# A change to a kernel

A Trainium2 kernel in raw Bass. Each change is traced through the code before it is run; then its result is given, and at the end why.

## The inputs

From the reference program:

~~~python
D_MODEL = 1024
BATCH = 1
SEQ = 512
DEPTH = 2
MIX_WIDTH = D_MODEL
HEAD_DIM = 64
N_HEADS_DIFF = MIX_WIDTH // (4 * HEAD_DIM)
N_HEADS_FOX = MIX_WIDTH // (2 * HEAD_DIM)
DIFF_WIDTH = N_HEADS_DIFF * 2 * HEAD_DIM
FOX_WIDTH = N_HEADS_FOX * HEAD_DIM
IN_WIDTH = 3 * DIFF_WIDTH + 3 * FOX_WIDTH + N_HEADS_FOX
ROT_DIM = HEAD_DIM // 4
ROPE_THETA = 500000.0
Q_BLOCK = 128
D_FF = ((8 * D_MODEL // 3 + 255) // 256) * 256
EPS = 1e-6
NEG_INF = -1e30
DEPTH_2 = 1
M_HEADS = 4
M_HEAD_DIM = 128
M_WIDTH = M_HEADS * M_HEAD_DIM
M_CHUNK = 128
CONV_WIDTH = 4
N_HEADS = 8
N_KV_GROUPS = 2
N_REP = N_HEADS // N_KV_GROUPS
N_HEAD_DIM = 64
N_WIDTH = N_HEADS * N_HEAD_DIM
N_KV_WIDTH = N_KV_GROUPS * N_HEAD_DIM
CMP_BLOCK = 32
CMP_STRIDE = 16
CMP_HIDDEN = 2 * N_HEAD_DIM
SEL_BLOCK = 64
SEL_TOPK = 16
WINDOW = 512
NSA_Q_BLOCK = 64
REL_BUCKETS = 32
REL_MAX_DIST = 1024
N_BRANCH = 2
BRANCH_WIDTH = 512
D_FF_2 = -(-8 * D_MODEL // (3 * 256)) * 256
RMS_EPS = 1e-6
BIG = 1e9
def setup_inputs(seed=0):
    out = dict(first_inputs(seed))
    for name, value in second_inputs(seed + 1).items():
        if name != "x":
            out[name + "_2"] = value
    return out
def setup_inputs(seed=0):
    import zlib
    import numpy as np
    out = dict(_drawn_inputs(seed))
    spreads = {}
    factors = {'g_norm_mix_2': 8.0,
     'b_in_2': 6.618,
     'g_mlstm_head_2': 32.5,
     'pe_cmp_2': 7.815,
     'rel_bias_2': 3.209,
     'g_norm_ffn_2': 7.515,
     'g_final_2': 8.137}
    for name, (base, spread) in spreads.items():
        noise = np.random.default_rng([zlib.crc32(name.encode()), seed]).standard_normal(out[name].shape)
        drawn = base * np.exp(spread * noise) if base else spread * noise
        out[name] = __import__('jax').numpy.asarray(drawn.astype(out[name].dtype))
    for name, factor in factors.items():
        out[name] = (out[name] * factor).astype(out[name].dtype)
    return out
~~~

## The kernel

This version passes the check below. Parts that the changes do not touch are left out, as marked.

~~~python
from contextlib import ExitStack
from dataclasses import dataclass
import math
import numpy as np
import concourse.bass as bass
from concourse import mybir
F32 = mybir.dt.float32
F32R = mybir.dt.float32r
BF16 = mybir.dt.bfloat16
I32 = mybir.dt.int32
ALU = mybir.AluOpType
ACT = mybir.ActivationFunctionType
AX = mybir.AxisListType.X
P = 128
D = 1024
T = 512
NT = T // P
# ... lines 18 to 21 left out
HD = 64
# ... lines 23 to 27 left out
N_DIFF, N_FOX = 4, 8
C_MQ, C_MK, C_MV, C_MO, C_IF, C_NQ, C_NKV, C_NG, C_MERGE = 0, 512, 1024, 1536, 2048, 2056, 2568, 3336, 3360
MH = 4
NH, NG_, NR = 8, 2, 4
CMP_BLOCK, CMP_STRIDE = 32, 16
NCMP = (T - CMP_BLOCK) // CMP_STRIDE + 1
# ... lines 34 to 36 left out
RAW_SLOTS = 4
PAIR_SLOTS = 3
SLAB = 1024
# ... lines 40 to 50 left out
K_ID, K_ROT, K_TRI, K_MASK, K_FREQ, K_HOT = 0, 128, 256, 768, 896, 897
NCONST = 897
# ... lines 53 to 95 left out
        self.e, self.done, self.n, self.at, self.final, self.passed = engine, done, 0, {}, final, {}
    def tick(self, *names):
        self.n += 1
        for name in names:
            self.at[name] = self.n
        return 1
# ... lines 102 to 106 left out
    def wait_ge(self, semaphore, value):
        if value and value > self.passed.get(semaphore.name, 0):
            self.passed[semaphore.name] = value
            self.e.wait_ge(semaphore, value)
# ... lines 111 to 114 left out
        self.turn, self.last, self.before = dict.fromkeys(self.groups, 0), {}, []
# ... lines 116 to 122 left out
        self.last[at] = use
# ... lines 124 to 127 left out
    def leave(self, lane, *names):
        for name in names:
            self.left[self.of[name]] = (lane.done, lane.n)
# ... lines 131 to 134 left out
def program(nc, a, out):
    ctx = ExitStack()
    with ctx:
# ... lines 138 to 141 left out
        X = sb("x_residual", [P, NT, D])
# ... lines 143 to 145 left out
        ARENA = sb("arena", [P, ARENA_WORDS])
# ... lines 147 to 152 left out
        RAW = [sb(f"weights{i}", [P, SLAB]) for i in range(RAW_SLOTS)]
# ... lines 154 to 157 left out
        CST = sb("shape_consts", [P, NCONST])
        VC = sb("vector_columns", [P, NVEC])
        PEC = sb("position_columns", [P, 2 * CMP_BLOCK])
# ... lines 161 to 164 left out
        DIAG = sb("diag_rstd", [P, NT, P])
# ... lines 166 to 171 left out
        JUNK = sb("junk", [P, T])
        NEGC = sb("neg_decay", [8, T])
# ... lines 174 to 180 left out
        IDENT = CST[:, K_ID:K_ID + P]
        TRI = CST[:, K_TRI:K_TRI + T]
        MASK = CST[:, K_MASK:K_MASK + P]
        def arena(at, *shape):
            n = int(np.prod(shape))
            assert at + n <= ARENA_WORDS
            v = ARENA[:, at:at + n]
            if len(shape) == 2:
                return v.rearrange("p (a b) -> p a b", a=shape[0])
            if len(shape) == 3:
                return v.rearrange("p (a b c) -> p a b c", a=shape[0], b=shape[1])
            return v
        pe_done, act_done, dve_done, pool_done = (sem(f"{n}_done") for n in ("pe", "act", "dve", "pool"))
        weights_in = [sem(f"weights{i}_arrival") for i in range(RAW_SLOTS)]
# ... lines 195 to 203 left out
        ROWS, PER = arena(0, P), arena(128, P)
        REVB = BVR[0:NH, 0:REV]
        BFG = NLAM[:, 8:12]
        QA, KA, QB, KB = (arena(2048 * i, 4, T) for i in range(4))
        V = arena(8192, NT, D)
        FG, FGT = arena(12288, 2, T)[0:N_FOX], arena(13312, NT * N_FOX)
        ROPE = [DIAG[:, :, :].rearrange("p t n -> p (t n)"), RTMP[:, :]]
        TURN = [arena(15360 + 512 * i, T) for i in range(3)]
        SILU = [arena(11264 + 512 * i, T) for i in range(2)]
        FULL = [arena(12288 + 512 * i, T) for i in range(2)]
        ATTN_E = [arena(12288 + 512 * i, T) for i in range(6)] + [arena(16384, T), JUNK[:, :]]
        TOK_WORDS = TOK[:, :, :].rearrange("p a b -> p (a b)")
        ATTN_P = [arena(15360, 2, 2, 256), TOK_WORDS[:, 2048:4096].rearrange("p (h j q) -> p h j q", h=2, j=4)]
        DIFF_OUT = [TOK_WORDS[:, 512 * h:512 * h + 512] for h in range(N_DIFF)]
        SQUARES, RSTD = GROW[:, 0:512], GROW[:, 512:1024]
        QK = arena(0, 8, T)
        VA = arena(4096, NT, MH, P + 1)
        SO = arena(6160, MH, T)
        KTOK = arena(8208, NT, MH, P)
        RM = arena(10256, NT, T)
        HH = TOK_WORDS[:, 0:NT * MH * (P + 1)].rearrange("p (c h e) -> p c h e", c=NT, h=MH)
        DG = TOK_WORDS[:, 2048:4096].rearrange("p (c h e) -> p c h e", c=NT, h=MH)
        CONV_IN = [arena(12304 + 516 * i, 516) for i in range(2)]
        CONV_ACC = [arena(13336 + 512 * i, T) for i in range(2)]
        VW = [arena(12304 + 129 * i, P + 1) for i in range(2)]
        CST8 = arena(12562, MH, P + 1)
        PM = [arena(13078 + 128 * i, P) for i in range(3)]
        PTM = [arena(13462 + 128 * i, P) for i in range(3)]
        O1 = [arena(13846 + 129 * i, P + 1) for i in range(2)]
# ... lines 233 to 239 left out
        NM2, SI, EM, WK, DC = (SM[:, 292 + 16 * i:308 + 16 * i] for i in range(5))
        DEN, SSM, FAC = SM[:, 372:388], SM[:, 388:404], SM[:, 404:420]
        KC, VCM, KS = (TOK_WORDS[:, at:at + T] for at in (2064, 2576, 3088))
        NQ = arena(0, 4, T)
# ... lines 244 to 251 stand in the diff
        W2K = W2C[:, 0:2, :].rearrange("p a d -> p (a d)")
        MERGE_G = [TOK[:, 3, i * 512:i * 512 + 512] for i in range(2)]
        FIRST = [COS[:, :], SIN[:, :], GROW[:, 0:512], GROW[:, 512:1024], TOK[:, 2, 0:512], TOK[:, 2, 512:1024],
                 DIAG[:, :, :].rearrange("p t n -> p (t n)"), RTMP[:, :]]
# ... lines 256 to 259 left out
        def plan_features(name, w, c0, width, kt=ND):
            for s in range(0, width, P):
                plan.append(((*name, c0 + s), kt, P, True,
                             [(slice(0, P), slice(0, P), w[0:kt * P, c0 + s:c0 + s + P].rearrange("(k p) c -> p k c", p=P))]))
        def plan_pieces(name, w, columns):
            pieces, at = [], 0
            for c0, c1 in columns:
                pieces.append((slice(0, P), slice(at, at + c1 - c0), w[:, c0:c1].rearrange("(k p) c -> p k c", p=P)))
                at += c1 - c0
            plan.append((name, ND, P, True, pieces))
        def plan_tokens(name, w, columns, kt, k_start=0):
            width = sum(c1 - c0 for c0, c1 in columns)
            step = SLAB // width
            for k in range(0, kt, step):
                n, pieces, at = min(step, kt - k), [], 0
                for c0, c1 in columns:
                    pieces.append((slice(0, P), slice(at, at + c1 - c0),
# ... lines 277 to 286 left out
        for layer in range(LAYERS):
# ... lines 288 to 293 left out
            for _, c, m in FILL:
# ... lines 295 to 303 left out
        for i in range(NT * MH):
            if i in MLSTM_GATE_AT:
                plan_features(("M", "merge", 0), w, C_MERGE + MLSTM_GATE_AT[i] * P, P)
            if i in (3, 7, 11):
                plan_features(("M", "kv"), w, C_NKV + P * (i // 4), P)
        for m in range(4):
            plan_pieces(("M", "nq", m), w, [(C_NQ + HD * m, C_NQ + HD * (m + 1)),
                                            (C_NQ + 256 + HD * m, C_NQ + 256 + HD * (m + 1))])
        plan_features(("M", "kv"), w, C_NKV + 512, P)
        plan_tokens(("M", "nv"), w, [(C_NKV + 384, C_NKV + 512), (C_NKV + 640, C_NKV + 768)], ND)
        def plan_branch(n, d):
            if n == 0:
                plan_features(("M", "branch", n), a["w_branch_2"][0, n], d * P, P, 4)
            else:
                plan.append((("M", "branch", n, d * P), 4, P, True,
                             [(slice(HD * g, HD * (g + 1)), slice(0, P),
                               a["w_branch_2"][0, n][256 * g:256 * (g + 1), d * P:(d + 1) * P].rearrange("(k p) c -> p k c", p=HD))
# ... lines 321 to 329 stand in the diff
            if what == "gate":
                plan_features(("M", "merge", 0), w, C_MERGE + d * P, P)
            else:
                plan_branch(0, d)
        for d in range(ND):
# ... lines 335 to 339 left out
        SLAB_AT = {name: i for i, (name, *_) in enumerate(plan)}
        assert len(SLAB_AT) == len(plan)
        arrived, pair_use, split_slabs = [], [], []
        for i, (_, kt, width, split, pieces) in enumerate(plan):
            earlier = arrived[i - RAW_SLOTS] if i >= RAW_SLOTS else 0
# ... lines 345 to 348 left out
        def raw_view(i):
            _, kt, width, _, _ = plan[i]
            return RAW[i % RAW_SLOTS][:, 0:kt * width]
        def pair_view(i, which):
            _, kt, width, _, _ = plan[i]
            return PAIRS[pair_use[i] % PAIR_SLOTS][:, which, 0:kt * width]
        def hi_lo(v, *index):
            return v[(slice(None), 0) + index], v[(slice(None), 1) + index]
        @dataclass
        class Step:
# ... lines 359 to 363 left out
            maps: list
            turned: list
            before: object
            bias: list = None
# ... lines 368 to 385 left out
        halves = [slice(HD * j, HD * (j + 1)) for j in range(2)]
# ... lines 387 to 451 left out
        STEPS["M"] = nsa_steps()
        BIAS_LAST = {}
        for s, (steps, _) in STEPS.items():
# ... lines 455 to 478 left out
        def emit(engines, counted):
# ... lines 480 to 497 left out
            def tensor_program():
# ... lines 499 to 501 left out
                def bank(name, group=None):
                    use = banks.take(name, group or cycle[0])
                    pe.wait_ge(*banks.vacant(use))
                    return PSUM[banks.at[use]]
                def slab(name):
                    i = taken[0]
                    assert plan[i][0] == name, (plan[i][0], name)
                    taken[0] += 1
                    _, kt, width, split, _ = plan[i]
                    if not split:
                        return i, None, None
                    pe.wait_ge(dve.done, dve["split", i])
                    hi, lo = (pair_view(i, which).rearrange("p (k c) -> p k c", k=kt) for which in range(2))
                    return i, hi, lo
                def matmuls(out_ap, pairs):
                    for j, (l, r) in enumerate(pairs):
                        last = e.matmul(out_ap, l, r, start=(j == 0), stop=(j == len(pairs) - 1))
# ... lines 519 to 527 left out
                def feature_tile(name, source, kt=ND):
# ... lines 529 to 535 left out
                    matmuls3(out_ap[:, tokens], [((hi[:, k, :], lo[:, k, :]), hi_lo(source, k, tokens)) for k in range(kt)]
                             ).then_inc(done, tick(name, ("used", i)))
                def token_tiles(name, width, source, kt, ready=None, tail=1):
# ... lines 539 to 541 left out
                    for group in [[k0] for k0 in starts[:-tail]] + [starts[-tail:]]:
                        slabs = [slab((*name, k0)) for k0 in group]
                        for t in range(NT):
# ... lines 545 to 547 left out
                            for (i, hi, lo), k0 in zip(slabs, group):
                                for k in range(k0, min(k0 + step, kt)):
# ... lines 550 to 555 left out
                                    last = e.matmul(outs[t][:, 0:width], sh, wh, start=False, stop=(k == kt - 1))
                                if t == NT - 1 or k == kt - 1:
                                    last.then_inc(done, tick(*([(*name, t)] if k == kt - 1 else []),
                                                             *([("used", i)] if t == NT - 1 else [])))
                def turn_norm(s, begin):
                    for t in range(NT):
                        for k0 in (0, 4):
                            out_ap = bank((s, "turn", t, k0))
                            pe.wait_ge(dve.done, dve[s, "diag", t])
                            for k in range(4):
                                last = e.matmul(out_ap[:, k * P:(k + 1) * P], X[:, t, (k0 + k) * P:(k0 + k + 1) * P], DIAG[:, t, :],
                                                start=True, stop=True)
                            last.then_inc(done, tick((s, "turn", t, k0)))
# ... lines 569 to 574 left out
                def scores(u):
                    outs = [bank((*u.name, "s", j)) for j in range(2)]
                    for j, (l, r) in enumerate(u.maps):
                        last = e.matmul(outs[j][:, 0:u.w], l, r, start=True, stop=u.kind == "nsa")
                        if u.kind == "nsa":
                            last.then_inc(done, tick((*u.name, "s", j)))
# ... lines 581 to 584 left out
                def turn_weights(u, rows):
                    for j in range(1 if u.kind == "diff" else 2):
# ... lines 587 to 594 left out
                        for c, n in CHUNKS(u):
                            last = e.transpose(out_ap[0:n, at + c:at + c + P], rows[j][:, c:c + n], IDENT)
                        if j == 1 or not u.joint:
                            last.then_inc(done, tick((*u.name, "turned", 0 if u.joint else j)))
                def weigh_values(g):
# ... lines 600 to 603 left out
                    for u in g.steps:
                        for j in range(len(u.turned)):
                            lane = dve if turned_by_vector(u, j) else act
                            pe.wait_ge(lane.done, lane[*u.name, "pt", j])
                    for r, c0, c1, l, moving, start, stop in g.products:
                        last = e.matmul(out_ap[r, c0:c1], l, moving, start=start, stop=stop)
                    last.then_inc(done, tick(g.name))
# ... lines 611 to 635 left out
                e.transpose(bank("columns")[:, 0:NVEC], ROWS[0:NVEC, :], CST[0:NVEC, 0:NVEC]).then_inc(done, tick("columns"))
                e.transpose(bank("positions")[:, 0:64], PER[0:64, :], CST[0:64, 0:64]).then_inc(done, tick("positions"))
# ... lines 638 to 641 left out
                for layer in range(LAYERS):
# ... lines 643 to 656 left out
                    for t in range(NT):
                        last = e.transpose(out_ap[:, N_FOX * t:N_FOX * (t + 1)], NEGC[:, t * P:(t + 1) * P], CST[0:N_FOX, 0:N_FOX])
                    last.then_inc(done, tick((s, "logs")))
# ... lines 660 to 662 left out
                    for t in range(NT):
                        last = e.matmul(out_ap[0:N_FOX, t * P:T], FGT[:, N_FOX * t:N_FOX * (t + 1)], TRI[:, 0:T - t * P],
                                        start=(t == 0), stop=(t == NT - 1))
                    last.then_inc(done, tick((s, "sums")))
# ... lines 667 to 699 left out
                feature_tile(("M", "gates"), HT)
                for m in range(8):
                    feature_tile(("M", "mqk", C_MQ + m * P), HT)
                out_ap = bank(("M", "gates turned"))
                pe.wait_ge(dve.done, dve["M", "gates"])
                for t in range(NT):
                    last = e.transpose(out_ap[:, 32 * t:32 * t + 32], JUNK[0:32, t * P:(t + 1) * P], CST[0:32, 0:32])
                last.then_inc(done, tick(("M", "gates turned")))
                token_tiles(("M", "mv"), 512, HT, ND)
# ... lines 709 to 713 left out
                    feature_tile(("M", "mo", C_MO + m * P), HT)
# ... lines 715 to 719 left out
                for c in range(NT):
                    out_ap = bank(("M", "keys", c))
                    for h in range(MH):
                        last = e.transpose(out_ap[:, h * P:(h + 1) * P], QK[:, 4 + h, c * P:(c + 1) * P], IDENT)
                    last.then_inc(done, tick(("M", "keys", c)))
                for i in range(NT * MH + 2):
# ... lines 726 to 732 left out
                    if 1 <= i <= NT * MH:
                        out_ap = bank(("M", "turned", i - 1))
                        pe.wait_ge(dve.done, dve["M", "weights", i - 1])
                        e.transpose(out_ap[:, 0:P], PM[(i - 1) % 3], IDENT).then_inc(done, tick(("M", "turned", i - 1)))
# ... lines 737 to 745 left out
                    if i < NT * MH and c < NT - 1:
                        out_ap = bank(("M", "outer", i))
                        pe.wait_ge(dve.done, dve["M", "vw", i])
                        lane = dve if c % 2 == 0 else act
                        pe.wait_ge(lane.done, lane["M", "keys", c])
                        e.matmul(out_ap[:, 0:P + 1], KTOK[:, c, h, :], VW[i % 2], start=True, stop=True
                                 ).then_inc(done, tick(("M", "outer", i)))
                    if i in MLSTM_GATE_AT:
                        feature_tile(("M", "merge", 0, C_MERGE + MLSTM_GATE_AT[i] * P), HT)
                    if i in (3, 7, 11):
                        feature_tile(("M", "kv", C_NKV + P * (i // 4)), HT)
                for m in range(4):
                    feature_tile(("M", "nq", m), HT)
                for h in range(MH):
                    out_ap = bank(("M", "h turned", h))
                    pe.wait_ge(dve.done, dve["M", "normed", NT - 1])
                    for c in range(NT):
                        last = e.transpose(out_ap[:, c * P:(c + 1) * P], HH[:, c, h, 0:P], IDENT)
                    last.then_inc(done, tick(("M", "h turned", h)))
                feature_tile(("M", "kv", C_NKV + P * 4), HT)
                token_tiles(("M", "nv"), 256, HT, ND)
                def branch(n, d, y):
                    pe.wait_ge(dve.done, dve["M", "ym", MH - 1] if n == 0 else dve["M", "yn lo", NR - 1])
# ... lines 769 to 790 stand in the diff
                    out_ap = bank(("M", "vc", g))
                    e.matmul(out_ap[0:NCMP, 0:HD], HIDT[:, 1, 32 * g:32 * g + NCMP], W2C[:, 2, :], start=True, stop=True
                             ).then_inc(done, tick(("M", "vc", g)))
                def ready(u):
                    if u.p == 0 and u.t == 0:
                        pe.wait_ge(dve.done, dve["M", "compressed"])
                        pe.wait_ge(act.done, act["M", "kv", 1])
                        pe.wait_ge(dve.done, dve["M", "kv", 4])
                def fill(at):
                    if at in GATE_AT:
                        feature_tile(("M", "merge", 0, C_MERGE + GATE_AT[at] * P), HT)
# ... lines 802 to 805 left out
                    feature_tile(("M", "merge", 1, C_MERGE + D + d * P), HT)
                    branch(1, d, YNT)
                for half in range(2):
                    token_tiles(("M", "out", half), 512, MIX, ND, lambda k, t: pe.wait_ge(dve.done, dve["M", "mix", k]), 1 + half)
                turn_norm("ffn2", [("M", "gate", 0), ("M", "up", 0)])
                feed_forward("M")
            def vector_program():
                e, done, tick = dve.e, dve.done, dve.tick
                split_to = [0]
                def settle():
                    dve.wait_ge(done, dve.n)
# ... lines 817 to 826 left out
                def full(name):
                    dve.wait_ge(pe.done, pe[name])
                    return banks[name]
                def diag(s, t):
# ... lines 831 to 833 left out
                    e.tensor_scalar(DIAG[:, t, :], IDENT, NST[:, 4 + t:5 + t], None, ALU.mult).then_inc(done, tick((s, "diag", t)))
# ... lines 835 to 860 left out
                def attend(s, rows, fill):
# ... lines 862 to 864 left out
                    for i in range(n + LAG):
                        if i < n:
                            u, st = steps[i], STATS[i % 16]
                            for j in range(2):
# ... lines 869 to 872 left out
                                else:
# ... lines 874 to 877 left out
                                    e.tensor_tensor_reduce(row(i, j)[:, 0:u.w], bank[:, 0:u.w], u.bias[j](BIAS[use % 4]), -1.0, u.floor,
                                                           ALU.add, ALU.min, st[:, j:j + 1]).then_inc(done, tick((*u.name, "max", j)))
# ... lines 880 to 898 left out
                        if 3 <= i <= n + 2:
                            u = steps[i - 3]
                            for j in range(len(u.turned)):
                                if turned_by_vector(u, j):
# ... lines 903 to 905 left out
                                    e.tensor_copy(u.turned[j], turned_bank(u, bank)).then_inc(done, tick((*u.name, "pt", j)))
                                    banks.leave(dve, (*u.name, "turned", j))
                        if 1 <= i <= n and steps[i - 1].kind == "diff":
# ... lines 909 to 911 left out
                            e.scalar_tensor_tensor(row(i - 1, 0)[:, 0:u.w], row(i - 1, 1)[:, 0:u.w], st[:, 6:7], row(i - 1, 0)[:, 0:u.w],
                                                   ALU.mult, ALU.add).then_inc(done, tick((*u.name, "mixed")))
# ... lines 914 to 917 left out
                                out_hi, out_lo, name = YNT[:, 0, g.tile, :], YNT[:, 1, g.tile, :], ("M", "yn lo", g.tile)
# ... lines 919 to 921 left out
                            if s != "M" and g.tile < N_DIFF:
# ... lines 923 to 927 left out
                def weigh_rows(s, half, t, added):
# ... lines 929 to 932 left out
                    if added:
                        y = TOK[:, t, cols]
                        dve.wait_ge(act.done, act[s, "kept", half, t] if t % 2 else 0)
                        e.tensor_tensor(y, bank[:, :], y, ALU.add).then_inc(done, tick((s, "added", half, t)))
# ... lines 937 to 967 left out
                def add_to_x(name, t, half):
                    bank = full((*name, t))
                    dst = X[:, t, half * 512:half * 512 + 512]
                    e.tensor_tensor(dst, bank[:, :], dst, ALU.add).then_inc(done, tick((name, "x", t)))
                    banks.leave(dve, (*name, t))
                def log_sigmoid(dst, src, tmp, name):
                    settle()
                    e.tensor_scalar(dst, src, 0.0, None, ALU.min).then_inc(done, tick())
                    e.scalar_tensor_tensor(tmp, src, -1.0, src, ALU.mult, ALU.max).then_inc(done, tick((*name, "size")))
# ... lines 977 to 982 left out
                e.tensor_copy(IDB[:, :], IDENT).then_inc(done, tick())
# ... lines 984 to 988 left out
                e.tensor_scalar(ang, ang, CST[:, K_FREQ:K_FREQ + 1], None, ALU.mult).then_inc(done, tick())
                for quarter, arg, name in ((0.0, arena(9728, T), "sin angle"), (0.25, arena(11264, T), "cos angle")):
                    settle()
                    e.tensor_scalar(whole, ang, 1.0 / (2 * math.pi), quarter, ALU.mult, ALU.add).then_inc(done, tick())
                    for shift in (12582912.0, -12582912.0):
                        settle()
                        e.tensor_scalar(whole, whole, shift, None, ALU.add).then_inc(done, tick())
                    src = ang
                    for c in (6.28125, 0.0019350051879882812, 3.019916050561733e-07):
                        settle()
                        e.scalar_tensor_tensor(arg, whole, -c, src, ALU.mult, ALU.add).then_inc(done, tick())
                        src = arg
                    settle()
                    e.tensor_scalar(arg, arg, quarter * 2 * math.pi, 3.1415925, ALU.add, ALU.min).then_inc(done, tick())
# ... lines 1003 to 1008 left out
                e.tensor_copy(PEC[:, :], full("positions")[:, 0:64]).then_inc(done, tick("positions"))
# ... lines 1010 to 1031 left out
                for layer in range(LAYERS):
# ... lines 1033 to 1043 left out
                    def crossed(c, m):
# ... lines 1045 to 1049 left out
                        e.tensor_tensor(dst[:, m, :], dst[:, m, :], tmp, ALU.add).then_inc(done, tick((s, "qk", c, m)))
# ... lines 1051 to 1125 left out
                e.tensor_copy(JUNK[0:32, :], full(("M", "gates"))[0:32, :]).then_inc(done, tick(("M", "gates")))
                banks.leave(dve, ("M", "gates"))
                for m in range(8):
# ... lines 1129 to 1140 left out
                    for j in range(1, CONV):
                        settle()
                        e.scalar_tensor_tensor(acc, cin[:, j:j + T], col(j), acc, ALU.mult, ALU.add).then_inc(done, tick())
# ... lines 1144 to 1146 left out
                        e.tensor_scalar(QK[:, m, :], QK[:, m, :], P ** -0.5, None, ALU.mult).then_inc(done, tick(("M", "qk", m)))
                e.tensor_tensor(GT32, full(("M", "gates turned"))[:, 0:128].rearrange("p (t c) -> p t c", t=NT),
                                BVR[:, 768:800].unsqueeze(1).to_broadcast([P, NT, 32]), ALU.add).then_inc(done, tick(("M", "gate rows")))
                banks.leave(dve, ("M", "gates turned"))
                settle()
                e.tensor_tensor(LF.rearrange("p (c h) -> p c h", c=NT), IFG[:, :, 4:8],
                                BFG.unsqueeze(1).to_broadcast([P, NT, MH]), ALU.add).then_inc(done, tick())
# ... lines 1154 to 1156 left out
                for t in range(NT):
                    e.tensor_tensor(VA[:, t, :, 0:P], full(("M", "mv", t))[:, :].rearrange("p (h e) -> p h e", h=MH),
                                    BVR[:, 0:512].rearrange("p (h e) -> p h e", h=MH), ALU.add).then_inc(done, tick(("M", "va", t)))
                    banks.leave(dve, ("M", "mv", t))
                e.tensor_copy(BCBL, full(("M", "sums"))[:, 0:32]).then_inc(done, tick())
# ... lines 1162 to 1170 left out
                for m in range(MH):
# ... lines 1172 to 1175 left out
                    e.tensor_tensor(r3, b3, MASK.unsqueeze(1).to_broadcast([P, MH, P]), ALU.add).then_inc(done, tick(("M", "masked", m)))
# ... lines 1177 to 1180 left out
                for c in range(NT):
# ... lines 1182 to 1185 left out
                    e.tensor_tensor(MP[:, 4 * c + 4:4 * c + 8], BL[:, s], MX[:, s], ALU.add).then_inc(done, tick())
# ... lines 1187 to 1191 left out
                e.tensor_tensor(SI, MP[:, 0:16], NM2, ALU.add).then_inc(done, tick())
                e.tensor_tensor(EM, NM2, BC, ALU.subtract).then_inc(done, tick())
                e.tensor_tensor(WK, R, MX, ALU.subtract).then_inc(done, tick())
                e.tensor_tensor(DC, MP[:, 0:16], MX, ALU.subtract).then_inc(done, tick(("M", "powers")))
                for c in range(0, NT, 2):
                    e.tensor_copy(KTOK[:, c, :, :].rearrange("p h e -> p (h e)"), full(("M", "keys", c))[:, :]
                                  ).then_inc(done, tick(("M", "keys", c)))
                    banks.leave(dve, ("M", "keys", c))
                dve.wait_ge(act.done, act["M", "keys", NT - 1])
                def kv_tile(dst, col):
                    splits_for(("M", "kv", C_NKV + P * col))
                    if col != 1:
                        c = VEC["b_kv"] + col
                        e.tensor_scalar(dst, full(("M", "kv", C_NKV + P * col))[:, :], VC[:, c:c + 1], None, ALU.add
                                        ).then_inc(done, tick(("M", "kv", col)))
# ... lines 1207 to 1215 left out
                for i in range(NT * MH + 2):
                    if i < NT * MH:
                        c, h = i // MH, i % MH
                        dve.wait_ge(act.done, act["M", "powers"])
                        if c < NT - 1:
                            if i >= 2:
                                dve.wait_ge(pe.done, pe["M", "outer", i - 2])
                            dve.wait_ge(done, dve["M", "va", c])
                            e.tensor_scalar(VW[i % 2], VA[:, c, h, :], WK[:, i:i + 1], None, ALU.mult).then_inc(done, tick(("M", "vw", i)))
                        bank = full(("M", "s", i))
                        dve.wait_ge(act.done, act["M", "ex", i])
                        e.tensor_tensor(PM[i % 3], bank[:, 0:P], PM[i % 3], ALU.mult).then_inc(done, tick(("M", "weights", i)))
# ... lines 1228 to 1233 left out
                                e.tensor_copy(CST8[:, h, :], bank[:, 0:P + 1]).then_inc(done, tick(("M", "state", i - 1)))
# ... lines 1235 to 1240 left out
                    if i >= 2:
# ... lines 1242 to 1244 left out
                            e.tensor_copy(HH[:, c, h, :], bank[:, 0:P + 1]).then_inc(done, tick(("M", "h", i - 2)))
                        else:
                            dve.wait_ge(act.done, act["M", "o", i - 2])
                            e.tensor_tensor(HH[:, c, h, :], bank[:, 0:P + 1], O1[i % 2], ALU.add).then_inc(done, tick(("M", "h", i - 2)))
# ... lines 1249 to 1252 left out
                    if i >= 2 and (i - 2) % MH == MH - 1:
                        pending = c = (i - 2) // MH
                        s = slice(4 * c, 4 * c + 4)
# ... lines 1256 to 1263 left out
                    if i in (3, 7, 11):
                        kv_tile((KC, VCM, KS)[i // 4], i // 4)
                normed(pending)
                for m in range(4):
                    splits_for(("M", "nq", m))
                    c = VEC["b_nq"] + m
                    e.tensor_scalar(NQ[:, m, :], full(("M", "nq", m))[:, :], VC[:, c:c + 1], None, ALU.add).then_inc(done, tick())
                    banks.leave(dve, ("M", "nq", m))
                    settle()
                    e.tensor_scalar(NQ[:, m, :], NQ[:, m, :], SCALE, None, ALU.mult).then_inc(done, tick(("M", "nq", m)))
                for h in range(MH):
                    g = VC[:, VEC["g_head"] + h:VEC["g_head"] + h + 1]
                    bank = full(("M", "h turned", h))
                    dve.wait_ge(act.done, act["M", "so", h])
                    e.scalar_tensor_tensor(GATED[h % 2], bank[:, :], g, SO[:, h, :], ALU.mult, ALU.mult).then_inc(done, tick(("M", "gated", h)))
                    banks.leave(dve, ("M", "h turned", h))
# ... lines 1280 to 1296 stand in the diff
                    banks.leave(dve, ("M", "nv", t))
                def first_product(d):
                    bank = full(("M", "branch", 0, d * P))
                    dve.wait_ge(act.done, act["M", "merge", 0, d])
                    e.tensor_tensor(FIRST[d], bank[:, :], FIRST[d], ALU.mult).then_inc(done, tick(("M", "first", d)))
                    banks.leave(dve, ("M", "branch", 0, d * P))
# ... lines 1303 to 1313 stand in the diff
                for g in range(NG_):
                    r = slice(HD * g, HD * (g + 1))
                    e.tensor_copy(KCC[r, 0:NCMP], bank[r, 32 * g:32 * g + NCMP]).then_inc(done, tick())
                banks.leave(dve, ("M", "kc"))
                for g in range(NG_):
                    e.tensor_copy(VCC[0:NCMP, HD * g:HD * (g + 1)], full(("M", "vc", g))[0:NCMP, 0:HD]
# ... lines 1320 to 1333 left out
                for d in range(ND):
# ... lines 1335 to 1343 left out
                    e.tensor_tensor(both, both, gate, ALU.add).then_inc(done, tick(("M", "both", d)))
                    dve.wait_ge(act.done, act["M", "mix hi", d])
                    e.tensor_tensor(MIX[:, 1, d, :], both, MIX[:, 0, d, :].bitcast(F32), ALU.subtract).then_inc(done, tick(("M", "mix", d)))
# ... lines 1347 to 1353 left out
                hidden_tiles("M", 0)
# ... lines 1355 to 1358 left out
                hidden_tiles("M", 1)
# ... lines 1360 to 1368 left out
            def scalar_program():
                e, done, tick = act.e, act.done, act.tick
                split_to = [0]
                def settle():
                    act.wait_ge(done, act.n)
                def tables():
                    e.preload_act_table_set("natural_log_exp_and_others")
                def splits(upto):
                    while split_to[0] < min(upto, len(plan)):
                        i = split_to[0]
                        split_to[0] += 1
                        if plan[i][3]:
                            act.wait_ge(weights_in[i % RAW_SLOTS], arrived[i])
                            if pair_use[i] >= PAIR_SLOTS:
                                act.wait_ge(pe.done, pe["used", split_slabs[pair_use[i] - PAIR_SLOTS]])
# ... lines 1384 to 1390 left out
                def full(name):
                    act.wait_ge(pe.done, pe[name])
                    return banks[name]
# ... lines 1394 to 1410 left out
                def attend(s, rows, fill):
# ... lines 1412 to 1414 left out
                    for i in range(n + LAG):
# ... lines 1416 to 1435 left out
                        if 3 <= i <= n + 2:
                            u = steps[i - 3]
                            for j in range(len(u.turned)):
                                if not turned_by_vector(u, j):
# ... lines 1440 to 1442 left out
                                    e.activation(u.turned[j], turned_bank(u, bank), ACT.Copy).then_inc(done, tick((*u.name, "pt", j)))
# ... lines 1444 to 1446 left out
                            if s == "M" or g.tile >= N_DIFF:
                                bank = banks[g.bank]
                                act.wait_ge(pe.done, pe[g.name])
                                out_hi = YNT[:, 0, g.tile, :] if s == "M" else MIXED[:, 0, g.tile, 256 * g.half:256 * g.half + 256]
# ... lines 1451 to 1473 left out
                def hidden_tiles(s, c):
                    for f in range(NFC * c, NFC * (c + 1)):
# ... lines 1476 to 1480 left out
                        e.activation(SILU[f % 2], bank[:, :], ACT.Silu).then_inc(done, tick((s, "silu", f)))
# ... lines 1482 to 1494 left out
                for r, n, cols, src in VECTOR_ROWS[0::2]:
                    e.dma_start(ARENA[r:r + n, cols[0]:cols[1]], src).then_inc(vectors_by_scalar_in, 16)
# ... lines 1497 to 1580 left out
                for m in range(8):
# ... lines 1582 to 1590 left out
                    e.activation(QK[:, m, :], CONV_ACC[m % 2], ACT.Silu).then_inc(done, tick(("M", "qk", m)))
# ... lines 1592 to 1599 left out
                act.wait_ge(dve.done, dve["M", "gate rows"])
# ... lines 1601 to 1609 left out
                def kv_tile(dst, col):
                    splits_for(("M", "kv", C_NKV + P * col))
                    if col == 1:
                        c = VEC["b_kv"] + col
                        e.activation(dst, full(("M", "kv", C_NKV + P * col))[:, :], ACT.Identity, bias=VC[:, c:c + 1]
                                     ).then_inc(done, tick(("M", "kv", col)))
# ... lines 1616 to 1625 left out
                for i in range(NT * MH + 2):
                    if i < NT * MH:
                        c, h = i // MH, i % MH
                        if i >= 3:
                            act.wait_ge(pe.done, pe["M", "turned", i - 3])
                        e.activation(PM[i % 3], RM[:, c, h * P:(h + 1) * P], ACT.Exp, bias=NM2[:, i:i + 1]).then_inc(done, tick(("M", "ex", i)))
                    if 1 <= i <= NT * MH:
                        c, h = (i - 1) // MH, (i - 1) % MH
                        bank = full(("M", "turned", i - 1))
# ... lines 1635 to 1637 left out
                        banks.leave(act, ("M", "turned", i - 1))
# ... lines 1639 to 1655 left out
                    if i in (3, 7, 11):
                        kv_tile((KC, VCM, KS)[i // 4], i // 4)
# ... lines 1658 to 1660 left out
                    splits_for(("M", "nq", m))
                for h in range(MH):
                    act.wait_ge(dve.done, dve["M", "gated", h])
                    e.activation(YM[:, 0, h, :], GATED[h % 2], ACT.Copy).then_inc(done, tick(("M", "ym hi", h)))
                kv_tile(KW, 4)
# ... lines 1666 to 1677 stand in the diff
                        splits_for(("M", "merge", 0, C_MERGE + GATE_AT[at] * P))
                    if at in BRANCH_AT:
                        splits_for(("M", "branch", 0, BRANCH_AT[at] * P))
                    if at - 1 in GATE_AT:
                        first_gate(GATE_AT[at - 1])
# ... lines 1683 to 1704 left out
                hidden_tiles("M", 0)
                for half in range(2):
                    slabs_of(("M", "down", 0, half), NFC, 512, 1 + half)
                hidden_tiles("M", 1)
# ... lines 1709 to 1713 left out
            def gpsimd_program():
                e, done, tick = pool.e, pool.done, pool.tick
                e.dma_start(CST[:, :], a["shape_constants"][:, 0:NCONST]).then_inc(consts_in, 16)
                e.dma_start(HOT, a["shape_constants"][0:BUCKETS, K_HOT:NTABLE]).then_inc(consts_in, 16)
                e.dma_start(POSI, a["positions"][0].partition_broadcast(P)).then_inc(positions_in, 16)
                for r, n, cols, src in VECTOR_ROWS[1::2]:
                    e.dma_start(ARENA[r:r + n, cols[0]:cols[1]], src).then_inc(vectors_in, 16)
# ... lines 1721 to 1725 left out
                for l in range(LAYERS):
                    e.dma_start(FBI[:, l:l + 1], a["forget_bias"][l].unsqueeze(1)).then_inc(rows_in, 16)
# ... lines 1728 to 1734 left out
                def gain_row(src, place):
                    pool.wait_ge(dve.done, dve[place])
                    e.dma_start(GROW[:, :], src.partition_broadcast(P)).then_inc(gain_in, 16)
                def bias_rows(use, src):
                    if use >= 4:
                        pool.wait_ge(dve.done, dve[BIAS_LAST[use - 4]])
                    e.dma_start(BIAS[use % 4][:, :], src).then_inc(bias_in[use % 4], 16)
                def attend(s, rows, bias_of, fill):
# ... lines 1743 to 1747 left out
                    for i in range(n + LAG):
                        fill(i)
                        if 1 <= i <= n:
                            u, st = steps[i - 1], STATS[(i - 1) % 16]
                            if u.kind != "diff":
                                pool.wait_ge(dve.done, dve[*u.name, "norm"])
                                for j in range(2):
                                    row = rows[(2 * (i - 1) + j) % 8][:, 0:u.w]
# ... lines 1756 to 1760 left out
                def strip_rows(i):
                    rows_of = REVB[:, P - 1 - 16 * i:P - 1 - 16 * i + T]
                    shifted = bass.AP(rows_of.tensor, rows_of.offset, [list(rows_of.ap[0]), [-1, 16], [1, T]])
                    pool.wait_ge(dve.done, dve["strips"])
                    e.dma_start(strip_dram[:, 16 * i:16 * i + 16, :], shifted).then_inc(strips_written, 16)
                for layer in range(LAYERS):
# ... lines 1767 to 1781 left out
                    if layer == 0:
                        pool.wait_ge(strips_written, 16 * len(STRIPS_AT))
                        for at, src in ((0, b_in[C_MV:C_MO]), (512, b_in[C_NKV + 384:C_NKV + 512]), (640, b_in[C_NKV + 640:C_NKV + 768]),
                                        (768, b_in[C_IF:C_NQ]), (776, b_in[C_NG:C_MERGE])):
                            e.dma_start(BVR[:, at:at + src.shape[0]], src.partition_broadcast(P)).then_inc(late_in, 16)
                        e.dma_start(BFG, a["b_fgate_2"][0].partition_broadcast(P)).then_inc(late_in, 16)
                        for at, j in ((0, 0), (1, 0), (2, 1)):
                            e.dma_start(W2C[:, at, :], a["w_cmp2_2"][0, j]).then_inc(late_in, 16)
                    gain_row(a["attn_post_g"][layer], (s, "heads"))
                    turned_norm(f"{s} ffn")
# ... lines 1792 to 1797 stand in the diff
                turned_norm("ffn2")
                gain_row(a["g_final_2"], ("ffn2", "lo", NT - 1, 0))
            def sync_program():
                e = sp.e
                for t in range(NT):
                    e.dma_start(X[:, t, :], a["x"][0, t * P:(t + 1) * P, :]).then_inc(x_in[t], 16)
                for i, (_, kt, width, split, pieces) in enumerate(plan):
                    if i >= RAW_SLOTS:
                        if plan[i - RAW_SLOTS][3]:
                            sp.wait_ge(dve.done, dve["split", i - RAW_SLOTS])
                        else:
                            sp.wait_ge(pe.done, pe["used", i - RAW_SLOTS])
                    view = raw_view(i).rearrange("p (k c) -> p k c", k=kt)
                    for parts, cols, src in pieces:
                        e.dma_start(view[parts, :, cols], src).then_inc(weights_in[i % RAW_SLOTS], 16)
# ... lines 1813 to 1826 left out
_INS = ['x', 'positions', 'attn_pre_g', 'w_in', 'forget_bias', 'lam_q1', 'lam_k1', 'lam_q2', 'lam_k2', 'diff_sub_g',
        'w_out', 'attn_post_g', 'ffn_pre_g', 'w_gate', 'w_up', 'w_down', 'ffn_post_g', 'g_norm_mix_2', 'w_in_2',
        'b_in_2', 'b_fgate_2', 'conv_qk_2', 'g_mlstm_head_2', 'pe_cmp_2', 'w_cmp1_2', 'w_cmp2_2', 'rel_bias_2',
# ... lines 1830 to 1849 left out
~~~

## The check

Each version is built for the chip and then run in the instruction-level simulator with its race detector on. The run must end, and the outputs must be finite and agree with the reference within bounds. A version can fail by a data race, a semaphore race, a deadlock, NaN or inf, wrong values, a read of memory that it has not written, or a refusal by the build. The simulator fills memory that was never written with NaN and refuses most reads of bytes that still belong to an earlier tile.

## Change 1, to the kernel above

~~~diff
--- before.py
+++ after.py
@@ -244,8 +244,8 @@
         GATED = [arena(4096 + 512 * i, T) for i in range(2)]
         KW = arena(3584, T)
         VSW = arena(4096, NT, 256)
-        XC = [arena(8192 + 2048 * j, CMP_BLOCK, 64) for j in range(2)]
-        HID, HIDT = arena(7168, 2, P), arena(7424, 2, 64)
+        XC = [arena(8208 + 2048 * j, CMP_BLOCK, 64) for j in range(2)]
+        HID, HIDT = arena(7168, P), arena(7424, 2, 64)
         KCC, VCC = arena(7552, P), arena(7680, P)
         NSA_E = [arena(8192 + 512 * i, T) for i in range(6)] + [arena(12288, T), TOK_WORDS[:, 1024:1536]]
         NSA_P = [arena(11264, 2, 2, 256), arena(5120, 2, 4, 256), TOK_WORDS[0:NCMP, 0:1024].rearrange("p (h q) -> p h q", h=2)]
@@ -321,9 +321,9 @@
                               for g in range(NG_)]))
         for d in range(MERGED_EARLY):
             plan_branch(0, d)
-        for j in range(2):
-            w1 = a["w_cmp1_2"][0, j].rearrange("(l d) h -> d l h", d=HD)
-            for l in range(0, CMP_BLOCK, 8):
+        for l in range(0, CMP_BLOCK, 8):
+            for j in range(2):
+                w1 = a["w_cmp1_2"][0, j].rearrange("(l d) h -> d l h", d=HD)
                 plan.append((("M", "compress", j, l), 8, P, False, [(slice(0, HD), slice(0, P), w1[:, l:l + 8, :]),
                                                                     (slice(HD, P), slice(0, P), w1[:, l:l + 8, :])]))
         for _, what, d in FILLED_AT:
@@ -769,22 +769,23 @@
                     feature_tile(("M", "branch", n, d * P), y, 4)
                 for d in range(MERGED_EARLY):
                     branch(0, d, YM)
-                for j in range(2):
-                    out_ap = bank(("M", "blocks", j))
-                    pe.wait_ge(dve.done, dve["M", "windows", 1])
-                    for l in range(0, CMP_BLOCK, 8):
-                        i, _, _ = slab(("M", "compress", j, l))
+                out_ap = bank(("M", "blocks"))
+                pe.wait_ge(pool.done, pool["M", "windows"])
+                for l in range(0, CMP_BLOCK, 8):
+                    pair = [slab(("M", "compress", j, l))[0] for j in range(2)]
+                    for i in pair:
                         pe.wait_ge(weights_in[i % RAW_SLOTS], arrived[i])
-                        w1 = RAW[i % RAW_SLOTS][:, :].rearrange("p (l h) -> p l h", l=8)
-                        for ll in range(8):
-                            last = e.matmul(out_ap[0:64, 0:P], XC[j][:, l + ll, :], w1[:, ll, :],
+                    for ll in range(8):
+                        for j, i in enumerate(pair):
+                            w1 = RAW[i % RAW_SLOTS][:, :].rearrange("p (l h) -> p l h", l=8)
+                            last = e.matmul(out_ap[halves[j], 0:P], XC[j][:, l + ll, :], w1[:, ll, :],
                                             start=(l + ll == 0), stop=(l + ll == CMP_BLOCK - 1))
-                        last.then_inc(done, tick(("used", i), ("M", "blocks", j, l)))
-                    out_ap = bank(("M", "hid turned", j))
-                    pe.wait_ge(act.done, act["M", "hid", j])
-                    e.transpose(out_ap[:, 0:64], HID[0:64, j, :], CST[0:64, 0:64]).then_inc(done, tick(("M", "hid turned", j)))
+                    last.then_inc(done, tick(*[("used", i) for i in pair], ("M", "blocks")))
+                out_ap = bank(("M", "hid turned"))
+                pe.wait_ge(act.done, act["M", "hid"])
+                e.transpose(out_ap[:, 0:P], HID, IDENT).then_inc(done, tick(("M", "hid turned")))
                 out_ap = bank(("M", "kc"))
-                pe.wait_ge(dve.done, dve["M", "hid turned", 1])
+                pe.wait_ge(dve.done, dve["M", "hid turned"])
                 pe.wait_ge(late_in, LATE_IN)
                 e.matmul(out_ap[:, 0:64], W2K, HIDT[:, 0, :], start=True, stop=True).then_inc(done, tick(("M", "kc")))
                 for g in range(NG_):
@@ -1280,17 +1281,6 @@
                     dve.wait_ge(act.done, act["M", "ym hi", h])
                     e.tensor_tensor(YM[:, 1, h, :], GATED[h % 2], YM[:, 0, h, :].bitcast(F32), ALU.subtract).then_inc(done, tick(("M", "ym", h)))
                 kv_tile(KW, 4)
-                dve.wait_ge(act.done, act["M", "kv", 1])
-                for j, src in enumerate((KC, VCM)):
-                    settle()
-                    e.memset(XC[j][:, :, :], 0.0).then_inc(done, tick())
-                    settle()
-                    for g in range(NG_):
-                        r = slice(HD * g, HD * (g + 1))
-                        rows = src[r]
-                        windows = bass.AP(rows.tensor, rows.offset, [list(rows.ap[0]), [1, CMP_BLOCK], [CMP_STRIDE, NCMP]])
-                        pos = PEC[r, CMP_BLOCK * j:CMP_BLOCK * (j + 1)].unsqueeze(2).to_broadcast([HD, CMP_BLOCK, NCMP])
-                        e.tensor_tensor(XC[j][r, :, 32 * g:32 * g + NCMP], windows, pos, ALU.add).then_inc(done, tick(("M", "windows", j)))
                 slabs_of(("M", "nv"), ND, 256, 1)
                 for t in range(NT):
                     e.tensor_tensor(VSW[:, t, :], full(("M", "nv", t))[:, 0:256], BVR[:, 512:768], ALU.add).then_inc(done, tick())
@@ -1303,11 +1293,11 @@
                 for d in range(MERGED_EARLY):
                     splits_for(("M", "branch", 0, d * P))
                     first_product(d)
-                for j in range(2):
-                    for l in range(0, CMP_BLOCK, 8):
+                for l in range(0, CMP_BLOCK, 8):
+                    for j in range(2):
                         splits_for(("M", "compress", j, l))
-                    e.tensor_copy(HIDT[:, j, :], full(("M", "hid turned", j))[:, 0:64]).then_inc(done, tick(("M", "hid turned", j)))
-                    banks.leave(dve, ("M", "hid turned", j))
+                e.tensor_copy(HIDT.rearrange("p a b -> p (a b)"), full(("M", "hid turned"))[:, 0:P]).then_inc(done, tick(("M", "hid turned")))
+                banks.leave(dve, ("M", "hid turned"))
                 e.memset(KCC[:, :], 0.0).then_inc(done, tick())
                 settle()
                 bank = full(("M", "kc"))
@@ -1666,12 +1656,11 @@
                 slabs_of(("M", "nv"), ND, 256, 1)
                 for d in range(MERGED_EARLY):
                     splits_for(("M", "branch", 0, d * P))
-                for j in range(2):
-                    for l in range(0, CMP_BLOCK, 8):
+                for l in range(0, CMP_BLOCK, 8):
+                    for j in range(2):
                         splits_for(("M", "compress", j, l))
-                    act.wait_ge(pe.done, pe["M", "blocks", j, CMP_BLOCK - 8])
-                    e.activation(HID[0:64, j, :], banks["M", "blocks", j][0:64, 0:P], ACT.Silu).then_inc(done, tick(("M", "hid", j)))
-                    banks.leave(act, ("M", "blocks", j))
+                e.activation(HID, full(("M", "blocks"))[:, 0:P], ACT.Silu).then_inc(done, tick(("M", "hid")))
+                banks.leave(act, ("M", "blocks"))
                 tables()
                 def fill(at):
                     if at in GATE_AT:
@@ -1792,6 +1781,19 @@
                     gain_row(a["ffn_post_g"][layer], (s, "gain row free"))
                     turned_norm(NORMS[2 * layer + 2])
                 pool.wait_ge(strips_written, 16 * len(STRIPS_AT))
+                pool.wait_ge(act.done, act["M", "ex", NT * MH - 1])
+                pool.wait_ge(pe.done, pe["M", "outer", (NT - 1) * MH - 1])
+                for j, (lane, src) in enumerate(((dve, KC), (act, VCM))):
+                    e.memset(XC[j][:, :, :], 0.0).then_inc(done, tick())
+                    pool.wait_ge(done, pool.n)
+                    pool.wait_ge(lane.done, lane["M", "kv", j])
+                    for g in range(NG_):
+                        r = slice(HD * g, HD * (g + 1))
+                        rows = src[r]
+                        windows = bass.AP(rows.tensor, rows.offset, [list(rows.ap[0]), [1, CMP_BLOCK], [CMP_STRIDE, NCMP]])
+                        pos = PEC[r, CMP_BLOCK * j:CMP_BLOCK * (j + 1)].unsqueeze(2).to_broadcast([HD, CMP_BLOCK, NCMP])
+                        e.tensor_tensor(XC[j][r, :, 32 * g:32 * g + NCMP], windows, pos, ALU.add).then_inc(done, tick(("M", "windows")))
+                        pool.wait_ge(done, pool.n)
                 pool.wait_ge(pe.done, pe["M", "h turned", MH - 1])
                 e.memset(NSA_P[2], 0.0).then_inc(done, tick(("M", "cleared")))
                 attend("M", NSA_E, lambda use: strip_dram[(use - N_FOX * LAYERS) // 2 + NR * (use % 2)], lambda at: None)
~~~

### Trace

1. Hunks in order.
- Views: `XC[j]` moves from 8192+2048j to 8208+2048j. `HID` becomes one [128,128] view at 7168.
- Plan: the eight compress slabs go from j-outer to l-outer.
- Tensor engine: one bank `("M","blocks")`, with j chosen by `halves[j]`. There is one `used` tick for a pair, one transpose, and a wait on `pool["M","windows"]`.
- Vector: the windows block and its wait on `act["M","kv",1]` go, and one HIDT copy replaces two.
- Scalar: one Silu over 128 rows.
- GpSimd: four waits plus the memsets and window adds, ahead of `attend`.

2. Arena words. `KTOK = arena(8208, NT, MH, P)` is 2048 words, 8208 to 10256. `RM = arena(10256, NT, T)` is 10256 to 12304. So XC[0] is exactly KTOK and XC[1] is exactly RM. `SO` is 6160 to 8208, and `VW` begins at 12304. The 16-word shift keeps the early memset off live SO, and XC[1] ends where VW begins. VA ends at 6160 and is not touched.

3. Can the memset of XC[0] reach KTOK too early? KTOK is read by `e.matmul(out_ap[:, 0:P + 1], KTOK[:, c, h, :], ...)` for c < 3, so the last is i = 11. The wait is `pe["M","outer",(NT-1)*MH-1]`, which is (4-1)*4-1 = 11. The writes are keys 0 and 2 on vector, 1 and 3 on scalar. Keys 0, 1 and 2 precede the outer matmuls that wait on their lanes. Key 3 has no outer matmul; vector waits on it through `act["M","keys",NT-1]`, and it precedes `ex` 15 in the scalar engine's FIFO and counter. Waiting for `ex` 15 therefore covers it.

4. Can the memset of XC[1] reach RM too early? The printed reader is `e.activation(PM[i % 3], RM[:, c, h*P:...], ACT.Exp, ...)`, last at i = NT*MH-1 = 15, and that is the tick waited on. The vector masking writes RM before its `powers` tick, and the exponentials use NM2, which comes from that vector work. Part of the masking and scalar wait lines is left out. Nothing printed reads RM after the loop.

5. Do the window adds read finished inputs? `(dve, KC)` with j=0 waits on `dve["M","kv",0]`; `(act, VCM)` with j=1 waits on `act["M","kv",1]`. The tile writers are `if col != 1` on vector and `if col == 1` on scalar, and `(KC, VCM, KS)[i // 4]` puts column 0 in KC and column 1 in VCM. The lanes match. PEC is written by vector long before kv 0, so the same counter covers it. The largest window index is 31 + 16*30 = 511, inside the 512-word row. Partitions come from dim 0 only.

6. Is memset to add safe on GpSimd? The Trainium skill's GPSIMD page warns that consecutive Pool instructions are no barrier between its cores. Here `pool.wait_ge(done, pool.n)` stands after the memset and after each add. All operands are SBUF, so the engine's PSUM ban is not met. Whatever the adds do not write, columns 31 and 63 of each group of 64 included, keeps the memset zeros, so no unwritten NaN enters the matmul.

7. `tick(("M","windows"))` occurs four times. Does the tensor engine wait for the last? The old code ticked `("M","windows",j)` twice, once per g, under one name; in the printed `tick`, `self.at[name] = self.n` keeps the last. The lookup method is left out. `final` is a constructor argument, and lookups forward of emission, such as the tensor engine's `pool["M","windows"]`, need completed counts. The last of four is the value so obtained.

8. KC and VCM now stay live until GpSimd reads them. Who overwrites TOK words 2064 to 3088? FIRST[4] and FIRST[5] are words 2048 to 3072. Gates filled in the attend follow tensor work that stands after `blocks`, which waits on windows. Gates in the mLSTM loop cannot be tiles 4 or 5 without destroying KC, live there from i = 3 in the version that passed. The gate tables are left out; no printed line makes a new overwriter. MERGE_G overlaps VCM's last 16 words, but it also overlaps KS, which the attend needs, so it comes later.

9. Two accumulation groups in one bank. For l=0, ll=0: j=0 starts on partitions 0-63, then j=1 starts on 64-127. Does the second start clear the first's bits? The PSUM page confines the clear to the quadrants written: 0-1 and 2-3 are disjoint, and it calls such groups independent. A middle trip, l=8 ll=3, accumulates in each half; the last, l=24 ll=7, stops both. Both use all 128 rows of K, so only the column tile differs. Output width is 128 fp32, 512 bytes of a 2 KiB bank, starting at partition 0 or 64.

10. Values: row 64j+32g+n of `HID` holds hidden units. Transposed with IDENT, column 64j+32g+n lands in `HIDT[:, j, 32g+n]`, which is the flattened copy of 128 columns. `kc` uses HIDT[:,0] and `vc` uses HIDT[:,1,32g:...], as needed. HID (7168-7296) covers dead SO: scalar waited on every `dve["M","gated",h]` first. HIDT at 7424 does not overlap HID, and NSA_P[1] ends at 7168.

11. Slots. Let the compress slabs be c to c+7; pair k takes c+2k and c+2k+1, in the plan's new order, so the `slab` name assertion holds. Two of four RAW slots are held at a time. Slab c+4 waits for `used` c, ticked by the last matmul of pair 0 (j=1), and tensor matmuls complete in order. Pair 3 ticks c+6 and c+7. There is no circular need: the tensor engine waits only for arrivals and windows. Windows need kv 0, kv 1, `outer` 11 and `ex` 15, all ahead of it.

12. Scalar runs `splits_for` through c+7 before Silu. The body of that helper is left out, but the last bound equals the old one, and the tensor engine finishes all eight `used` ticks without needing `hid`. The old mid-way wait on hid 0 is gone, so the cycle risk shrinks.

13. Removed ordering. Vector's dropped wait on kv 1 served VCM, which only GpSimd now reads, and `ready` still waits on it. The tensor engine loses the indirect wait on vector's KW tile, but `ready` names `dve["M","kv",4]`; VSW is ahead of `dve["M","compressed"]` on vector.

14. NSA_E and NSA_P overwrite XC (8192 to 12800). Vector's first row write follows a score bank, and scores follow every `blocks` matmul in tensor order, so no old reader remains.

15. Weighing. No fault was found. The riskiest new access is the GpSimd memset of XC[1] over RM while the mLSTM loop drains; `pool.wait_ge(act.done, act["M","ex", NT * MH - 1])` closes it, with the `outer` 11 wait closing KTOK. What remains is in omitted lines: gate tables and the masking block. The forecast is a pass.

Verdict before the run: it passes the check (chance of passing: 87 in 100).

### Result

The version passed the check. It also gave the right result on a Trainium2 chip.

## Why change 1 passed

A near version failed with a data race:

~~~text
RaceCondition: Single-core race (core 0)
READ(arena) without proper synchronization with prior op WRITE(arena) which is Pool instruction #155, but this READ is only synchronized with Pool instructions through #154.
Prior Instruction I-16843 :  PL Memset wait:S[pe_done]>=649 out=[dt.float32@arena_set+8192:[[16896, 128], [1, 2048]]] mode=Const constant=0  update:S[pool_done]++1
[cut]
~~~

From that version to this one:

~~~diff
--- before.py
+++ after.py
@@ -245,5 +245,5 @@
         KW = arena(3584, T)
         VSW = arena(4096, NT, 256)
-        XC = [arena(8192 + 2048 * j, CMP_BLOCK, 64) for j in range(2)]
+        XC = [arena(8208 + 2048 * j, CMP_BLOCK, 64) for j in range(2)]
         HID, HIDT = arena(7168, P), arena(7424, 2, 64)
         KCC, VCC = arena(7552, P), arena(7680, P)
~~~

The pass holds mainly on where `XC[0]` starts. `SO = arena(6160, MH, T)` ends at word 8208, and its last head, `SO[:, 3, :]`, is words 7696 to 8208. Vector reads it in the "gated" `e.scalar_tensor_tensor`. That needs `("M", "h turned", 3)`, after the mLSTM loop.

The memset now runs on GpSimd and waits only for `strips_written`, `ex` 15 and `outer` 11. None of these orders it after that read. `arena(8208 + 2048 * j, ...)` therefore makes the views disjoint: `XC[0]` is 8208 to 10256, exactly `KTOK`, and `XC[1]` is 10256 to 12304, exactly `RM`. The `outer` and `ex` waits close those two.

The near version started at 8192, so its memset covered SO's last 16 words. The message names that Pool memset, `arena_set+8192`, 2048 words, waiting on `pe_done`, and an arena READ ordered only through Pool #154. The reader is cut; it is likely the gated read for h = 3.

The kernel before change 1 also used 8192, but its memset ran on Vector after the gated reads, behind `settle()`.

The deciding rule is from the code and the skill pages: engines run independently, so overlapping bytes need a wait or must not overlap.

The trace in hindsight. Step 2 decided it: "The 16-word shift keeps the early memset off live SO", with 8208, 10256 and 12304 all right on recount. Steps 3 and 4 close the two buffers that the views do cover.

Step 1 is false in one count: "four waits plus the memsets". The hunk adds five wait lines: `ex`, `outer`, the lane's `kv`, and `pool.wait_ge(done, pool.n)` twice.

Step 15 ranks RM as the riskiest access; the near run puts the failure at SO. Steps 4, 7, 8 and 12 lean on left-out lines (masking, lookup, gate tables, `splits_for`). The simulator pass settles those doubts for the simulator; on the chip, the stated right result shows only that run.

To carry over. When a memset or write moves to another engine, list every view sharing its words, and check that the new engine's waits cover the last reader and the last writer of each, down to a 16-word overlap.
